# A change to a kernel

A Trainium2 kernel in raw Bass. Each change is traced through the code before it is run; then its result is given, and at the end why.

## The inputs

From the reference program:

~~~python
D_MODEL = 1024
BATCH = 1
SEQ = 512
DEPTH = 2
MEM_LEN = 256
EPS = 1e-6
SSM_HEADS = 16
SSM_HEAD_DIM = 64
D_SSM = SSM_HEADS * SSM_HEAD_DIM
SSM_GROUPS = 4
SSM_STATE = 128
SSM_CONV = 4
SSM_CHUNK = 128
CONV_CH = D_SSM + 2 * SSM_GROUPS * SSM_STATE
MLA_HEADS = 16
QK_NOPE = 64
QK_ROPE = 32
V_DIM = 64
Q_LORA = 384
KV_LORA = 256
D_ATTN = MLA_HEADS * V_DIM
ROPE_THETA = 10000.0
Q_BLOCK = 128
D_MIX = D_SSM + D_ATTN
_O1 = D_SSM
_O2 = _O1 + CONV_CH
_O3 = _O2 + SSM_HEADS
_O4 = _O3 + Q_LORA
_O5 = _O4 + KV_LORA
D_IN = _O5 + QK_ROPE
IN_SPLITS = (_O1, _O2, _O3, _O4, _O5)
MEM_HEADS = 4
MEM_HEAD_DIM = D_MODEL // MEM_HEADS
D_FF = 2816
FFN_CONV = 3
CTX_LEN = 256
GRID_W = 64
N_MIXERS = 3
HEAD_DIM = 64
N_HEADS = D_MODEL // HEAD_DIM
N_KV_HEADS = max(1, N_HEADS // 4)
NA_WIN_H = 8
NA_WIN_W = 16
NA_QCOLS = 16
NA_KCOLS = NA_QCOLS + NA_WIN_W
SWA_RADIUS = 128
D_FF_2 = ((8 * D_MODEL // 3 + 127) // 128) * 128
CONV_W = 3
RMS_EPS = 1e-6
NEG_INF = -1e30
def setup_inputs(seed=0):
    out = dict(first_inputs(seed))
    for name, value in second_inputs(seed + 1).items():
        if name != "x":
            out[name + "_2"] = value
    return out
def setup_inputs(seed=0):
    import zlib
    import numpy as np
    out = dict(_drawn_inputs(seed))
    spreads = {}
    factors = {'ssm_norm': 3.758,
     'q_norm': 4.401,
     'attn_out_norm': 3.351,
     'norm_mem_q': 8.0,
     'norm_mem_kv': 8.0,
     'norm_ffn': 3.464,
     'ffn_conv_b': 3.363,
     'g_attn_2': 8.0,
     'g_ffn_2': 6.501,
     'na_g_q_2': 8.0,
     'na_g_k_2': 8.0,
     'na_rpb_2': 6.698,
     'swa_g_q_2': 8.0,
     'swa_g_k_2': 8.0,
     'swa_sink_2': 8.0,
     'ffn_conv_b_2': 6.983}
    for name, (base, spread) in spreads.items():
        noise = np.random.default_rng([zlib.crc32(name.encode()), seed]).standard_normal(out[name].shape)
        drawn = base * np.exp(spread * noise) if base else spread * noise
        out[name] = jnp.asarray(drawn.astype(out[name].dtype))
    for name, factor in factors.items():
        out[name] = (out[name] * factor).astype(out[name].dtype)
    return out
~~~

## The kernel

This version passes the check below. Parts that the changes do not touch are left out, as marked.

~~~python
from contextlib import ExitStack
import numpy as np
import concourse.bass as bass
from concourse import mybir
F32 = mybir.dt.float32
F32R = mybir.dt.float32r
I32 = mybir.dt.int32
ALU = mybir.AluOpType
ACT = mybir.ActivationFunctionType
AX = mybir.AxisListType
P = 128
SEQ, CTX, DM = 512, 256, 1024
LAYERS = 2
KD = DM // P
# ... lines 15 to 21 left out
QL, KVL = 384 // P, 256 // P
MLA_HEADS, PAIRS = 16, 8
# ... lines 24 to 27 left out
HEADS, HD, KV_HEADS = 16, 64, 4
# ... lines 29 to 31 left out
RING = 4
TILE = 1024
SMALL = QL + KVL + 2
# ... lines 35 to 39 left out
WHOLE = ("mla",)
def linears():
    plan = []
    for l in range(LAYERS):
        plan += [(("small", l), SMALL, KD), (("xbc", l), XBC, KD), (("z", l), KD, KD), (("mla", l), 2 * PAIRS, 0),
# ... lines 45 to 59 left out
class Linear:
    def __init__(self, key, tile0, split0, chunk0, n_m, n_k):
        self.tile0, self.split0, self.chunk0, self.n_m, self.n_k = tile0, split0, chunk0, n_m, abs(n_k)
# ... lines 63 to 65 left out
        self.done = tile0 + self.tiles
        self.pairs = n_k < 0
        self.used, self.used0 = ("tile_used", split0) if self.split else ("raw_used", tile0)
def place_linears():
    at, tile, split, chunk = {}, 0, 0, 0
    for key, n_m, n_k in linears():
        lin = at[key] = Linear(key, tile, split, chunk, n_m, n_k)
        tile += lin.tiles
        split += lin.tiles if lin.split else 0
        assert (tile - split) % RING == 0
        chunk += n_m if n_k else {"mla": 0}.get(key[0], 2 if n_m == 8 else 1)
        lin.freed = chunk
    return at, tile
def columns():
# ... lines 80 to 84 left out
    for l in range(LAYERS):
        for name, k in (("norm_mix", KD), ("conv_w", TAPS * XBC), ("conv_b", XBC), ("dskip", KD), ("ssm_norm", KD),
                        ("q_norm", QL), ("kv_norm", KVL), ("attn_norm", KD), ("mq_norm", KD), ("mkv_norm", KD),
# ... lines 88 to 100 left out
def build(nc, a_stream, a_x, a_mem, a_ctx, a_pos, a_cols, a_const, a_bias, a_mod, a_out):
    L, n_tiles = place_linears()
    COL, n_cols = columns()
    with ExitStack() as stack:
        place = {}
        def sb(name, shape, dt=F32):
            place[name] = nc.sbuf_base
            return stack.enter_context(nc.sbuf_tensor(name, shape, dt))
        def rounded(name, shape):
            return nc.alloc_sbuf_tensor_at(name + "_parts", shape, F32R, offset=place[name])
        def sem(name):
            return stack.enter_context(nc.semaphore(name))
        LINE = 2048
        sb("lead", [P, (LINE - (nc.sbuf_base + 31) // 32 * 32 % LINE) // 4])
        ring = sb("ring", [P, RING, TILE])
        x = sb("x", [P, KD, SEQ])
        h = sb("h", [P, KD, SEQ])
        ctx = sb("ctx", [P, KD, CTX])
        hc = sb("hc", [P, KD, CTX])
        sq = sb("sq", [P, 4, SEQ])
        conv = sb("conv", [P, 4, SEQ])
        rstd = sb("rstd", [P, SEQ])
        lines = sb("lines", [P, 5, SEQ])
        rope_q, rope_kc, rope_ks, var, std = (lines[:, i, :] for i in range(5))
        quarters = sb("quarters", [P, 4, SEQ])
        prob, probT = quarters[:, 0:2, :], quarters[:, 2:4, :]
        ARENA = 23040
        arena = sb("arena", [P, ARENA])
        assert all(place[name] % LINE == 0 for name in ("ring", "x", "h", "ctx", "hc", "sq", "conv", "rstd", "lines", "quarters", "arena"))
# ... lines 130 to 140 left out
        raw2 = sb("raw2", [P, 2, 2])
        esink = sb("esink", [P, 2, 2])
        inv_row = sb("inv_row", [P, P])
        sum_t = sb("sum_t", [P, 2 * QB])
        mixed_t = sb("mixed_t", [P, QB])
        pair_of_ones = sb("pair_of_ones", [P, KD, 2])
        root_t = sb("root_t", [P, QB])
        var_t = sb("var_t", [P, QB])
# ... lines 149 to 157 stand in the diff
            n = int(np.prod(shape))
            assert at + n <= ARENA
            v = of[:, at:at + n]
            return v if len(shape) == 1 else v.rearrange(
                "p (" + " ".join("abc"[:len(shape)]) + ") -> p " + " ".join("abc"[:len(shape)]),
                **{k: s for k, s in zip("abc", shape)})
        def cut_parts(at, *shape):
            return cut(at, *shape, of=arena_parts)
# ... lines 166 to 172 left out
        w_high, w_rest = cut_parts(18432, 2, TILE), cut_parts(20480, 2, TILE)
        small = cut(12288, SMALL, SEQ)
# ... lines 175 to 177 left out
        dt_raw = small[:, QL + KVL, :]
# ... lines 179 to 183 left out
        spare = [t[:, :, :].rearrange("p a b -> p (a b)").rearrange("p (g n) -> p g n", n=SEQ) for t in (ctx, hc)]
# ... lines 185 to 187 left out
        btok = hc[:, 0:6, :].rearrange("p a b -> p (a b)").rearrange("p (g c n) -> p g c n", g=GROUPS, c=3)
        ecs, mdec = sq, conv
        cs_h = [prob[:, 0, 0:512], prob[:, 1, 0:512], probT[:, 0, 0:512], probT[:, 1, 0:512]]
        mod_tile = [spare[0][:, 0:2, :], spare[0][:, 2:4, :], sq[:, 0:2, :], sq[:, 2:4, :]]
# ... lines 192 to 194 left out
        m_h, m_rest = cut_parts(16384, KD, MEM), cut_parts(12288, KD, MEM)
# ... lines 196 to 200 left out
        g_rest = [cut_parts(15360 + 1024 * i, 2, SEQ) for i in range(2)]
        def chunks_at(at):
            return [cut_parts(at + k * SEQ, SEQ) for k in range(KD)]
        last512 = cut_parts(ARENA - SEQ, SEQ)
        rest_mix = [quarters_parts[:, k, :] for k in range(4)] + chunks_at(15872)[:4]
        rest_mq, rest_ffn, rest_ssm = chunks_at(0), chunks_at(FF * SEQ), chunks_at(4096)
        o_high, oc_high, z_high = cut_parts(0, KD, SEQ), cut_parts(16384, KD, CTX), cut_parts(8192, KD, SEQ)
        rest_na = [quarters_parts[:, k, :] for k in range(4)] + [lines_parts[:, k, :] for k in range(3)] + [last512]
        rest_na_ctx = [cut_parts(12288 + k * CTX, CTX) for k in range(KD)]
# ... lines 210 to 215 left out
        v2_shifted = nc.alloc_sbuf_tensor_at("v2_shifted", [P, 3, DM], F32, offset=place["rstd"])
# ... lines 217 to 220 left out
        bias_of = [t[:, :, :].rearrange("p a b -> p (a b)").rearrange("p (a b k) -> p a b k", a=2, b=QB) for t in (sq, conv)]
        S = {}
        for name in ("mem_in", "pos_in", "cols_in", "const_in", "tables_in", "ctx_in", "stored", "tile_used", "lin_free",
                     "sq_ready", "sq_added", "norm_mm", "mixed", "squared_gain", "final_done", "turned_sum", "spread", "var_ready", "std_ready", "newton", "rstd_ready", "normed", "modded",
                     "conv_base", "conv_tap", "xbc_ready", "silu_ready", "glu_ready",
                     "h_half", "h_ready", "raw_half", "raw_used", "tile_half", "half_ready", "rest_ready", "gh_ready", "g_ready", "ang", "trig", "rope_done", "kpe_mul", "kpe_ready", "q_proj", "q_evac", "k_evac", "v_evac", "o_evac",
                     "mla_inv", "mla_pn", "sc_done", "biased", "max_raw", "nm_ready", "p_done", "ri_ready", "pn_done", "pt_done",
                     "pt_ready", "pv_done", "dt_a", "dt_d", "tcol", "xs_t", "xd_evac", "xd2_ready", "b_t", "b_evac", "cb_done",
                     "cb_evac", "csb_done", "ecs_ready", "t_ready", "e_ready", "m_ready", "st_done", "prev_step",
# ... lines 230 to 236 stand in the diff
        mod_landed = [sem(f"mod_landed{i}") for i in range(MOD_TILES)]
        x_in = [sem(f"x_in{k}") for k in range(KD)]
        def wait(eng, name, value):
            if not isinstance(value, int) or value > 0:
                eng.wait_ge(S[name] if isinstance(name, str) else name, value)
        def repeat(eng, count, body, tail=False, head=1):
            for i in range(head if count > 2 else 1):
                body(i)
            if count == 2:
                body(1)
            elif count > 2:
                with eng.Fori(head, count - tail) as i:
                    body(i)
                if tail:
                    body(count - 1)
        norms = []
        class Norm:
            def __init__(self, n_chunks, width, features, exact=False, bank=4, pooled=False, tail=1, halves=True, turned=None, columns=1, slots=conv):
# ... lines 255 to 271 left out
                self.done = self.normed0 + n_chunks
# ... lines 273 to 275 left out
            def rows(self):
                return rstd[:, :self.w] if self.turned is None else ps[:, self.turned, :self.w]
            def stats(self):
                if self.turned is None:
                    return ps[:, self.bank, :self.w], std[:, :self.w], var[:, :self.w], rstd[:, :self.w]
# ... lines 281 to 284 left out
            def ready(self, k):
                return [("normed", self.normed0 + k + 1)]
        def squares_act(act, nm, src, ready, chunks=None, before={}):
            for k in chunks or range(nm.n):
# ... lines 289 to 294 left out
                if k >= 4 and nm.adds:
                    act.wait_ge(S["sq_added"], nm.add0 + max(1, k - 4))
                elif k >= 4:
                    act.wait_ge(S["norm_mm"], nm.mm0 + k - 3)
                act.activation(sq[:, k % 4, :nm.w], src(k), ACT.Square).then_inc(S["sq_ready"], 1)
        def squares_pool(pool, nm, chunks=None):
            for k in chunks or range(1, nm.adds + 1):
                pool.wait_ge(S["sq_ready"], nm.sq0 + k + 1)
                if k == 1:
                    wait(pool, "rstd_ready", nm.i)
                else:
                    pool.wait_ge(S["sq_added"], nm.add0 + k - 1)
                pool.tensor_tensor(std[:, :nm.w], sq[:, 0, :nm.w] if k == 1 else std[:, :nm.w], sq[:, k % 4, :nm.w], ALU.add)\
                    .then_inc(S["sq_added"], 1)
        def norm_pe(pe, nm, only=None):
            wait(pe, "std_ready", nm.i)
            wait(pe, "var_ready", nm.exact0)
            parts = [(std[:, :nm.w], "sq_added", nm.add0 + nm.adds)] if nm.adds else []
            parts += [(sq[:, k % 4, :nm.w], "sq_ready", nm.sq0 + k + 1) for k in range(nm.adds + bool(nm.adds), nm.n)]
# ... lines 314 to 343 left out
        def inverse_dve(dve, nm, spread=True):
# ... lines 345 to 350 left out
            wait(dve, "normed", nm.normed0)
# ... lines 352 to 371 left out
        def scale_dve(dve, nm, src, gain_of, dst, chunks=None, ready=lambda k: ()):
            for k in chunks or range(nm.n):
                for name, value in ready(k):
                    wait(dve, name, value)
                dve.scalar_tensor_tensor(out=dst(k), in0=src(k), scalar=gain_of(k), in1=nm.rows(), op0=ALU.mult,
                                         op1=ALU.mult).then_inc(S["normed" if nm.counted else "final_done"], 1)
# ... lines 378 to 382 left out
        def split_dve(dve, nm, src, gain_of, high, rest, shift=None, moved=None, chunks=None, before=None, inverse=True):
# ... lines 384 to 386 left out
            def scale(k):
                wait(dve, "rest_ready", nm.half0 + k - 3)
                dve.scalar_tensor_tensor(out=slot(nm, k), in0=src(k), scalar=gain_of(k), in1=nm.rows(), op0=ALU.mult,
                                         op1=ALU.mult).then_inc(S["normed"], 1)
            def leave(k):
                dve.wait_ge(S["half_ready"], nm.half0 + k + 1)
                to, top = rest(k), high(k).bitcast(F32)
                if moved:
                    ins = dve.tensor_tensor(to, moved(k), top, ALU.subtract)
                elif shift:
                    ins = dve.scalar_tensor_tensor(out=to, in0=slot(nm, k), scalar=shift(k), in1=top, op0=ALU.add,
                                                   op1=ALU.subtract)
                else:
                    ins = dve.tensor_tensor(to, slot(nm, k), top, ALU.subtract)
# ... lines 401 to 409 left out
        def high_act(act, nm, high, shift=None, moved=None, chunks=None):
            for k in chunks or range(nm.n):
                act.wait_ge(S["normed"], nm.normed0 + k + 1)
# ... lines 413 to 419 left out
                else:
                    act.activation(to, of_, ACT.Copy).then_inc(S["half_ready"], 1)
# ... lines 422 to 425 left out
        def follows(lin, n):
            return all(t < n_tiles and kinds[t].split and (kinds[t] is lin or kinds[t] not in after_attention) for t in range(lin.tile0 + min(n, lin.tiles), lin.tile0 + n + 1))
        splits = [t for t, lin in enumerate(kinds) if lin.split]
        def side_of(lin, i, c, side, tile):
            at = kinds[lin.tile0 + i * 4 + c] if isinstance(i, int) else lin
# ... lines 431 to 433 left out
        def turns(lin, i, c):
            if not isinstance(i, int):
                return False
            n = splits.index(lin.tile0 + i * 4 + c)
            return n >= 2 and kinds[splits[n]].pairs != kinds[splits[n - 2]].pairs
        def high_first(act, lin, i, c):
            if isinstance(i, int) and not follows(lin, i * 4 + c):
                return
            t = lin.tile0 + c
            act.wait_ge(landed[t % RING], i * 16 + 16 * (t // RING + 1))
            wait(act, "tile_used" if turns(lin, i, c) else "tile_half", i * 4 + (lin.split0 + c - 1))
            act.activation(side_of(lin, i, c, 0, w_high[:, t % 2, :]), side_of(lin, i, c, 0, ring[:, t % RING, :]), ACT.Copy)\
               .then_inc(S["h_half"], 1)
        def high_second(act, lin, i, c):
            if isinstance(i, int) and not follows(lin, i * 4 + c):
                return
            t = lin.tile0 + c
# ... lines 451 to 456 left out
        def rest(eng, lin, i, c):
# ... lines 458 to 466 left out
            wait(eng, "raw_used", i * 4 + t)
            eng.tensor_tensor(side_of(lin, i, c, 1, to), side_of(lin, i, c, 1, raw), side_of(lin, i, c, 1, top), ALU.subtract)\
               .then_inc(S["raw_used"], 1)
# ... lines 470 to 475 left out
        def rests(eng, lin, also=None):
# ... lines 477 to 485 left out
        def highs(act, lin, then={}):
# ... lines 487 to 490 left out
        def three(pe, out, w_h, w_r, x_h, x_r, start, stop):
            pe.matmul(out, w_h, x_h, start=start, stop=False)
            pe.matmul(out, w_h, x_r, start=False, stop=False)
            return pe.matmul(out, w_r, x_h, start=False, stop=stop)
        def banks_of(lin, n_tok=4):
# ... lines 496 to 498 left out
        def linear_pe(pe, lin, rhs, width, ready=lambda k: (), hook=None, midway=None, after=None, finish=True, head=1):
# ... lines 500 to 502 left out
            def chunk(i, j):
# ... lines 504 to 509 left out
                for k in range(lin.n_k):
# ... lines 511 to 518 left out
                    elif k % 8 == 4 and lin.split:
                        pe.wait_ge(S["raw_used"], i * u + t + 1)
                    elif k % 8 == 0:
                        pe.wait_ge(landed[t % RING], i * (16 * u * lin.per_m // RING) + 16 * (t // RING + 1))
                    out, block = ps[:, j, :width], slice((k % 8) * P, (k % 8 + 1) * P)
# ... lines 524 to 539 left out
            if lin.n_m >= u:
                repeat(pe, lin.n_m // u, lambda i: step(i, range(u)), head=head)
# ... lines 542 to 549 left out
        def linear_each(eng, lin, op, half=None, tail=False, head=1):
# ... lines 551 to 560 left out
            if lin.n_m >= u:
# ... lines 562 to 564 left out
                repeat(eng, lin.n_m // u, step, tail, head)
            for j in range(lin.n_m % u):
                chunk(lin.n_m // u, j)
        def rows_pe(pe, lin, lhs, n_tok, width, ready=lambda k: (), hook={}, after=None, bank=0):
            per = TILE // width
            for t in range(lin.tiles):
# ... lines 571 to 573 left out
                slot_at = (lin.tile0 + t) % 2
                pe.wait_ge(S["raw_half"], lin.split0 + t + 1)
                for kk in range(per):
                    if kk == per // 2:
                        pe.wait_ge(S["raw_used"], lin.tile0 + t + 1)
                    k = t_in * per + kk
                    part = slice(kk * width, (kk + 1) * width)
# ... lines 581 to 596 left out
        def rows_act(act, lin, n_tok, width, dst, then={}, bank=0):
            per = KD * width // TILE
            for t in range(lin.tiles):
# ... lines 600 to 602 left out
                if t % per == per - 1:
                    act.wait_ge(S["tile_used"], lin.split0 + t + 1)
                    at = bank + t // per * n_tok
                    act.activation(dst(t // per), ps[:, at:at + n_tok, :width], ACT.Copy).then_inc(S["lin_free"], 1)
# ... lines 607 to 619 left out
        def heads_of(a):
            return slice(a * HD, (a + 1) * HD)
# ... lines 622 to 672 left out
        def att_dve(dve, A, p, half, par, first, last, then={}):
            def top(un, u0, n):
                sc = psf[:, A.scores[n % 2]:A.scores[n % 2] + un["w"]]
                c = slice(n % 4, n % 4 + 1)
# ... lines 677 to 685 left out
            def normalise(un, u0, n):
                c = slice(n % 4, n % 4 + 1)
# ... lines 688 to 702 left out
        def att_act(act, A, p, half, par, first, last, then={}):
            def exps(un, u0, n):
                c = slice(n % 4, n % 4 + 1)
# ... lines 706 to 713 left out
            def copy(un, u0, n):
                act.wait_ge(S["pt_done"], u0 + (n + 1))
                wait(act, "pv_done", u0 + (n - 1))
                act.activation(A.probT[:, n % 2, 0:un["w"]], psf[:, A.turned[n % 2]:A.turned[n % 2] + un["w"]], ACT.Copy)\
# ... lines 718 to 739 left out
        INV_NA = LAYERS * MEM_UNITS
        INV_SWA = INV_NA + PAIRS * NA_UNITS
        class MlaUnit:
            def __init__(self, l, p, n):
                self.b, self.a, self.par = n // 2, n % 2, p % 2
                self.u = p * MLA_UNITS + n
                self.at = U_MLA[l] + self.u
                self.head = l * MLA_HEADS + 2 * p + self.a
                self.pair = l * PAIRS + p
                self.w = (self.b + 1) * P
                self.biased = B_MLA[l] + self.u + 1
                self.scores = ps[:, 3 + self.u % 3, 0:self.w]
                self.turned = ps[:, 6 + self.u % 2, 0:self.w]
# ... lines 753 to 758 stand in the diff
            lin = L["mla", l]
            i = l * PAIRS + p
            def tile(which):
                t = lin.tile0 + 2 * par + which
                pe.wait_ge(landed[t % RING], (p - par) * (16 * 2 // RING) + 16 * (t // RING + 1))
# ... lines 764 to 769 stand in the diff
                                   start=k == 0, stop=k == QL - 1)
# ... lines 771 to 776 stand in the diff
                                   start=k == 0, stop=k == KVL - 1)
                mm.then_inc(S["raw_used"], 1)
            def values():
                pe.wait_ge(S["q_evac"], 2 * i + 2)
                w = tile(1)
                for tok in range(QB):
                    for k in range(KVL):
                        mm = pe.matmul(ps[:, 1, tok * P:(tok + 1) * P], small[:, QL + k, tok * P:(tok + 1) * P],
                                       w[:, k * P:(k + 1) * P], start=k == 0, stop=k == KVL - 1)
                mm.then_inc(S["raw_used"], 1)
            return lambda: queries(0), lambda: queries(1), keys, values
        def mla_pe(pe, l):
            units = mla_units(l)
            first = U_MLA[l]
            pe.wait_ge(S["normed"], N[l]["kv"].done)
# ... lines 792 to 796 left out
            pe.wait_ge(S["dt_d"], 15 * (l + 1))
            def scores(un):
                wait(pe, "p_done", un.at - 2 if un.u >= 3 else first)
                if un.b == 0:
                    pe.wait_ge(S["q_evac"], un.head + 1)
                    pe.wait_ge(S["k_evac"], un.pair + 1)
                s = 2 * un.par + un.a
                pe.matmul(un.scores, qT[:, s, un.b * P:un.w], kT[:, s, 0:un.w], start=True, stop=True).then_inc(S["sc_done"], 1)
            def turn(un):
# ... lines 806 to 808 left out
                for kb in range(un.b + 1):
                    kk = slice(kb * P, (kb + 1) * P)
                    mm = pe.transpose(un.turned[:, kk], un.prob[:, kk], ident)
                mm.then_inc(S["pt_done"], 1)
            def values(un, un2):
                pe.wait_ge(S["pt_ready"], un2.at + 1)
                if un.b == 0:
                    pe.wait_ge(S["v_evac"], un.pair + 1)
                    wait(pe, "o_evac", 2 * un.pair)
# ... lines 818 to 837 left out
        def mla_rope_dve(dve, l):
            lo = slice(64, P)
            dve.wait_ge(S["lin_free"], L["small", l].freed)
            if l == 0:
                dve.wait_ge(S["rope_done"], 3)
            dve.tensor_tensor(small[lo, QL + KVL, :], small[lo, QL + KVL, :], rope_kc[lo, :], ALU.mult).then_inc(S["kpe_mul"], 1)
            dve.tensor_tensor(small[lo, QL + KVL + 1, :], small[lo, QL + KVL + 1, :], rope_ks[lo, :], ALU.mult)\
# ... lines 845 to 847 left out
            for s in range(4):
                dve.tensor_tensor(kT[lo, s, :], small[lo, QL + KVL, :], small[lo, QL + KVL + 1, :], ALU.add)\
                   .then_inc(S["kpe_ready"], 1)
        def mla_dve(dve, l):
            units = mla_units(l)
            pn0 = l * PAIRS * MLA_UNITS
            def evac_q(p, a):
                dve.wait_ge(S["q_proj"], 2 * (l * PAIRS + p) + a + 1)
# ... lines 856 to 881 left out
                        evac_q(p + 1, 0)
                elif n == 5 and p + 1 < PAIRS:
                    evac_q(p + 1, 1)
            normalise(units[-2])
            normalise(units[-1])
            out(PAIRS - 1)
        def mla_act(act, l):
            units = mla_units(l)
# ... lines 890 to 896 stand in the diff
                par = p % 2
                act.wait_ge(S["raw_used"], lin.tile0 + p * 2 + 2)
                if p >= 2:
                    act.wait_ge(S["pv_done"], U_MLA[l] + p * MLA_UNITS - MLA_UNITS)
                act.activation(vT[:, par * QB:(par + 1) * QB, :].rearrange("p b (t d) -> p b t d", t=3)[:, :, 0:3:2, :],
                               ps[:, 1, :].rearrange("p (b a d) -> p b a d", b=QB, a=2), ACT.Copy).then_inc(S["v_evac"], 1)
            def exps(un):
                act.wait_ge(S["nm_ready"], un.at + 1)
# ... lines 905 to 907 left out
            def copy(un):
# ... lines 909 to 911 left out
                act.activation(un.probT, un.turned, ACT.Copy).then_inc(S["pt_ready"], 1)
            evac_k(0)
            evac_v(0)
            for un in units:
                p, n = divmod(un.u, MLA_UNITS)
                exps(un)
                if un.u >= 2:
                    copy(units[un.u - 2])
                if n == 6 and p + 1 < PAIRS:
# ... lines 921 to 926 stand in the diff
            wait(pool, "rstd_ready", nm.i)
            def pair(p):
                pool.wait_ge(S["o_evac"], 2 * (l * PAIRS + p + 1))
                if isinstance(p, int) and p == 0:
# ... lines 931 to 940 stand in the diff
        def rope_dve(dve):
            lo = slice(64, P)
            ang, turns, red, sine = rope_tmp(lo)
            dve.wait_ge(S["pos_in"], 16)
            dve.wait_ge(S["cols_in"], 16)
            step = [0]
            def chain(ins):
                step[0] += 1
# ... lines 949 to 953 left out
            chain(dve.tensor_scalar(turns, turns, 12582912.0, None, ALU.subtract))
# ... lines 955 to 970 left out
            dve.tensor_scalar(rope_q[96:P, :], rope_tmp(slice(96, P))[3], cols[96:P, COL["q_sin"]:COL["q_sin"] + 1], MLA_SCALE, ALU.mult, ALU.mult)\
               .then_inc(S["rope_done"], 1)
        def rope_act(act):
            lo = slice(64, P)
# ... lines 975 to 978 left out
        r16 = slice(0, 16)
        def dt_act(act, l):
# ... lines 981 to 989 left out
            def log():
                act.wait_ge(S["dt_d"], d0 + 1)
                act.activation(row_of(4), row_of(3), ACT.Ln).then_inc(S["dt_a"], 1)
            def ends():
                act.wait_ge(S["dt_d"], d0 + 14)
# ... lines 995 to 999 left out
        def dt_dve(dve, l):
            a0, d0 = 9 * l, 15 * l
            def after(k, ins_of):
                wait(dve, "dt_d", d0 + k)
                ins_of().then_inc(S["dt_d"], 1)
# ... lines 1005 to 1007 left out
            after(1, lambda: dve.tensor_scalar(R(5), R(3), 1.0, None, ALU.subtract))
# ... lines 1009 to 1017 left out
            for c in range(QB):
                cc = slice(c * P, (c + 1) * P)
                after(10, lambda: dve.tensor_tensor_scan(row_of(7)[:, cc], ones[r16, :], row_of(2)[:, cc], 0.0, ALU.mult, ALU.add))
            dve.wait_ge(S["tcol"], l + 1)
            dve.tensor_copy(tcols[:, :, :], ps[:, 4, 0:192].rearrange("p (k n) -> p k n", k=3)).then_inc(S["dt_d"], 1)
# ... lines 1023 to 1031 left out
        CC = slice(0, QB)
        def ssd_pe(pe, l):
# ... lines 1034 to 1047 left out
            for g in range(GROUPS):
                if g >= 2:
                    pe.wait_ge(S["cb_evac"], l * GROUPS + g - 1)
                for c in range(QB):
                    cc = slice(c * P, (c + 1) * P)
# ... lines 1053 to 1066 left out
            norm_pe(pe, N[l]["attn"])
            decays(0)
            for g in range(GROUPS):
# ... lines 1070 to 1079 left out
                for q in range(2):
# ... lines 1081 to 1085 left out
                    for c in range(QB):
                        cc = slice(c * P, (c + 1) * P)
# ... lines 1088 to 1093 left out
        def ssd_act(act, l):
            for g in range(GROUPS):
                act.wait_ge(S["b_t"], l * GROUPS + g + 1)
                act.activation(btok[:, g, :, :], ps[:, 2 + g % 2, 0:384].rearrange("p (c n) -> p c n", c=3), ACT.Copy)\
                   .then_inc(S["b_evac"], 1)
            root_act(act, N[l]["attn"])
            for g in range(GROUPS):
# ... lines 1101 to 1103 left out
                for r in range(PER_GROUP):
# ... lines 1105 to 1109 left out
                    for c in range(QB):
                        cc = slice(c * P, (c + 1) * P)
# ... lines 1112 to 1120 left out
        def attention_highs(act, l, g):
            for k in (2 * g, 2 * g + 1):
                act.wait_ge(S["y_evac"], l * KD + k + 1)
                o_high_act(act, O_OUT[l] + k, "normed", N[l]["attn"].normed0 + k + 1, o_high[:, k, :], h[:, k, :])
        def ssd_dve(dve, l):
            dve.wait_ge(S["dt_d"], 15 * (l + 1))
# ... lines 1127 to 1135 left out
            for g in range(GROUPS):
                at = l * SSM_HEADS + g * PER_GROUP
                if g == 0:
                    inverse_dve(dve, N[l]["attn"])
# ... lines 1140 to 1203 left out
        def taps_dve(dve, lin, base0, taps0, width, taps, then=None, half=None, head=1):
# ... lines 1205 to 1220 left out
        def up_act(act, lin, key_w, key_b, base_tap, pair0, width, down, then=None, head=1):
# ... lines 1222 to 1234 left out
        def up_pool(pool, lin, pair0, width, down, split=True, then=None, head=1):
            def pair(i, q):
                if split:
                    rest(pool, lin, i, 2 * q + 2)
                    rest(pool, lin, i, 2 * q + 3)
                pool.wait_ge(S["silu_ready"], pair0 + i * 2 + (q + 1))
                pool.wait_ge(S["lin_free"], lin.chunk0 + i * 4 + (2 * q + 2))
                pool.tensor_tensor(glu[:, i * 2 + q, :width], conv[:, 2 * q, :width], conv[:, 2 * q + 1, :width], ALU.mult)\
                    .then_inc(S["glu_ready"], 1)
                if isinstance(i, int) and i == UP_GROUPS - 1:
                    split_input(pool, down, width, q)
                if then:
                    then(i, q)
# ... lines 1248 to 1255 left out
        PAIRS_G = FF // 2
        def down_pe(pe, key, width, ready, hook={}):
            lin = L[key]
            for n in range(lin.tiles):
                half, pair = divmod(n, PAIRS_G)
# ... lines 1261 to 1265 left out
                for m in range(4):
                    if m == 2:
                        mm.then_inc(S["tile_half"], 1)
                        pe.wait_ge(S["raw_used"], lin.tile0 + n + 1)
                    for kk in range(2):
# ... lines 1271 to 1273 left out
                        block = slice(kk * 512 + m * P, kk * 512 + (m + 1) * P)
# ... lines 1275 to 1279 left out
        def down_tiles(lin, eng, body, used=True):
# ... lines 1281 to 1284 left out
        def g_high_act(act, key, pair0, width, n):
            if n < L[key].tiles:
                pair, t = n % PAIRS_G, (L[key].tile0 + n) % 2
                act.wait_ge(S["glu_ready"], pair0 + 2 * pair + 2)
                if n > 1:
                    act.wait_ge(S["tile_used"], L[key].split0 + n - 1)
                act.activation(g_high[t][:, :, :width], glu[:, 2 * pair:2 * pair + 2, :width], ACT.Copy).then_inc(S["gh_ready"], 1)
        def split_input(eng, key, width, n):
            if n < L[key].tiles:
                pair, t = n % PAIRS_G, (L[key].tile0 + n) % 2
                eng.wait_ge(S["gh_ready"], D_AT[key] + n + 1)
                eng.tensor_tensor(g_rest[t][:, :, :width], glu[:, 2 * pair:2 * pair + 2, :width],
                                  g_high[t][:, :, :width].bitcast(F32), ALU.subtract).then_inc(S["g_ready"], 1)
# ... lines 1298 to 1338 left out
        def residual_dve(dve, lin, to, width, gate=None, then=None, half=None):
# ... lines 1340 to 1420 left out
        def copy_act(act, lin, to, width, func=ACT.Copy, scale=1.0, then={}):
# ... lines 1422 to 1427 left out
        def o_high_act(act, at, evac, value, to, of_):
            act.wait_ge(S[evac], value)
            act.activation(to, of_, ACT.Copy).then_inc(S["o_high"], 1)
        def o_rest_dve(dve, at, top, to, of_):
            dve.wait_ge(S["o_high"], at + 1)
            dve.tensor_tensor(to, of_, top.bitcast(F32), ALU.subtract).then_inc(S["o_rest"], 1)
        def out_tile(n):
            return n // 8 * 4 + n % 4, n % 8 >= 4
        def out_pe(pe, l, hook={}):
            lin = L["out", l]
            wait(pe, "lin_free", lin.chunk0)
            for n in range(lin.tiles):
# ... lines 1440 to 1444 left out
                for k in range(KD):
# ... lines 1446 to 1450 left out
                    if k == 4:
                        mm.then_inc(S["tile_half"], 1)
                        pe.wait_ge(S["raw_used"], t + 1)
                    block = slice(k * P, (k + 1) * P)
# ... lines 1455 to 1483 left out
        def mem_dve(dve, l):
            def out(hd):
                at = 2 * (hd % 2)
                dve.wait_ge(S["mo_high"], l * MEM_HEADS + hd + 1)
                dve.tensor_tensor(h_parts[:, 2 * hd:2 * hd + 2, :], ps[:, at:at + 2, :], o_high[:, 2 * hd:2 * hd + 2, :].bitcast(F32),
                                  ALU.subtract).then_inc(S["mo_evac"], 1)
            att_dve(dve, mem_pass(l), 0, 0, 0, True, True, {QB * hd + 7: lambda hd=hd: out(hd) for hd in range(MEM_HEADS - 1)})
            out(MEM_HEADS - 1)
        def mem_act(act, l):
            def out(hd):
                act.wait_ge(S["pv_done"], U_MEM[l] + (hd + 1) * QB)
                at = 2 * (hd % 2)
                act.activation(o_high[:, 2 * hd:2 * hd + 2, :], ps[:, at:at + 2, :], ACT.Copy).then_inc(S["mo_high"], 1)
            att_act(act, mem_pass(l), 0, 0, 0, True, True, {QB * hd + 6: lambda hd=hd: out(hd) for hd in range(MEM_HEADS - 1)})
            out(MEM_HEADS - 1)
        N = []
        for l in range(LAYERS):
            N.append(dict(mix=Norm(KD, SEQ, DM, True, bank=0, tail=4, turned=4), q=Norm(QL, SEQ, QL * P, True, halves=False),
                          kv=Norm(KVL, SEQ, KVL * P, True, bank=5, halves=False),
# ... lines 1503 to 1519 left out
        def qk_pe(pe, key, rhs, width, ready=lambda k: (), also=None, after=None, midway=None, finish=True):
            q0 = QK_AT[key]
            def hook(i, j):
# ... lines 1523 to 1526 left out
                pe.matmul(ps[:, 4 + j % 2, :width], K("blocks"), sq[:, j, :width], start=True, stop=True).then_inc(S["qsq_mm"], 1)
# ... lines 1528 to 1531 left out
        def qk_act(act, key, width, scaled):
            q0 = QK_AT[key]
            scale, bias = (1.0, "hd_eps") if scaled else (1.0 / HD, "eps")
            def op(i, j, m):
                if not (isinstance(i, int) and i == 0):
                    act.wait_ge(S["qsq_mm"], q0 + i * 4 + (j - 3))
                act.activation(sq[:, j, :width], ps[:, j, :width], ACT.Square).then_inc(S["qsq_ready"], 1)
# ... lines 1539 to 1543 left out
        def qk_dve(dve, key, width, dst, gain_of, then=None, half=None):
            q0 = QK_AT[key]
            def op(i, j, m):
                dve.wait_ge(S["lin_free"], L[key].chunk0 + m)
                dve.wait_ge(S["qstd_ready"], q0 + m + 1)
                dve.reciprocal(rstd[:, :width], root_of[j % 2][:, :width]).then_inc(S["qrstd_ready"], 1)
# ... lines 1550 to 1587 left out
        def duo_pe(pe, D):
# ... lines 1589 to 1605 left out
            def values(n):
# ... lines 1607 to 1609 left out
                block = D.blocks[v]
# ... lines 1611 to 1623 left out
            N = len(D.units)
# ... lines 1625 to 1638 left out
        def duo_exps_act(act, D, n):
# ... lines 1640 to 1642 left out
            wait(act, "ri_ready", D.inv0 + un.block - 1)
# ... lines 1644 to 1647 left out
        def duo_copy_act(act, D, n):
            act.wait_ge(S["pt_done"], D.u0 + n + 1)
            if n >= len(D.probT):
                wait(act, "pv_done", D.v0 + D.units[n - len(D.probT)].block + 1)
            act.activation(D.cut(D.probT, n), D.turned(n), ACT.Copy).then_inc(S["pt_ready"], 1)
        def duo_out_dve(dve, D, v):
            block, at = D.blocks[v], D.inv0 - INV_NA + v + 1
# ... lines 1655 to 1658 left out
            dve.tensor_tensor(block.to, block.view(psf[:, VALUES:VALUES + P]), block.view(inv_row[:, :]), ALU.mult).then_inc(S[D.evac], 1)
# ... lines 1660 to 1684 left out
        NA = Duo(U_NA, INV_NA, na_blocks(), na_prob, na_probT, "na_evac", [("lin_free", L["v", 0].chunk0 + 1)],
# ... lines 1686 to 1702 left out
        def na_dve(dve):
            added = [0]
            def top(n):
# ... lines 1706 to 1713 left out
                dve.tensor_reduce(top2[:, un.block % 2, un.c], NA.scores(n), AX.X, ALU.max, negate=True).then_inc(S["nm_ready"], 1)
# ... lines 1715 to 1720 left out
            N = len(NA.units)
# ... lines 1722 to 1733 left out
        def na_act(act):
            def high_of_pair(p, context):
                to, of_ = (oc_high, hc) if context else (o_high, h)
                done = (4, 6) if p else (6, 4)
                o_high_act(act, O_NA + p * 2 + context, "na_evac", p * NA_UNITS + done[context], to[:, p, :], of_[:, p, :])
            N = len(NA.units)
# ... lines 1740 to 1772 left out
        def swa_blocks():
            out = []
            for p in range(PAIRS):
                kv = p // 2
# ... lines 1777 to 1790 left out
        SWA = Duo(U_SWA, INV_SWA, swa_blocks(), swa_prob, swa_probT, "swa_evac",
# ... lines 1792 to 1795 left out
        def swa_dve(dve):
# ... lines 1797 to 1824 left out
            N, per = len(SWA.units), len(SWA.units) // PAIRS
# ... lines 1826 to 1835 left out
        def swa_act(act):
            def high_of_pair(p):
                o_high_act(act, O_SWA + p, "swa_evac", (p + 1) * SWA_UNITS, o_high[:, p, :], h[:, p, :])
            N, per = len(SWA.units), len(SWA.units) // PAIRS
# ... lines 1840 to 1909 left out
        block = stack.enter_context(nc.Block())
        @block.sync
        def _(sp):
            for k in range(0, KD, 2):
                sp.dma_start(x[:, k, :], a_x[:, k, :]).then_inc(x_in[k], 16)
            for t in range(RING):
                sp.dma_start(ring[:, t, :], a_stream[t]).then_inc(landed[t], 16)
            full = n_tiles // RING
            with sp.Fori(1, full) as i:
                for j in range(RING):
                    sp.wait_ge(S["raw_used"], i * RING + (j - RING + 1))
                    sp.dma_start(ring[:, j, :], a_stream[i * RING + j]).then_inc(landed[j], 16)
            for t in range(full * RING, n_tiles):
                sp.wait_ge(S["raw_used"], t - RING + 1)
                sp.dma_start(ring[:, t % RING, :], a_stream[t]).then_inc(landed[t % RING], 16)
# ... lines 1925 to 2004 left out
        def _(dve):
# ... lines 2006 to 2045 left out
            dve.tensor_scalar(nsink[:, :], cols[:, COL["sink"]:COL["sink"] + HEADS], -1.0, None, ALU.mult).then_inc(S["nsink_ready"], 1)
            for l in range(LAYERS):
                n = N2[l]
                if l == 0:
# ... lines 2050 to 2063 left out
                    def normed(i, j):
# ... lines 2065 to 2087 left out
        def _(act):
# ... lines 2089 to 2095 left out
            for l in range(LAYERS):
# ... lines 2097 to 2155 left out
                else:
                    def load_context():
                        act.wait_ge(S["mod_ready"], LAYERS * MOD_GROUPS)
                        act.dma_start(ctx[:, :, :], a_ctx).then_inc(S["ctx_in"], 16)
# ... lines 2160 to 2299 left out
def pack_stream(a):
# ... lines 2301 to 2316 left out
        put(("small", l), tiles_of(np.concatenate([w[:, o[2]:o[3]], w[:, o[3]:o[4]], a_blk, b_blk], 1)))
# ... lines 2318 to 2336 left out
    for l in range(LAYERS):
        w = (a["na_w_qkv_2"] if l == 0 else a["swa_w_qkv_2"])[0]
        kv = HEADS * HD if l == 0 else KV_HEADS * HD
# ... lines 2340 to 2436 left out
def kernel(**inputs):
# ... lines 2438 to 2452 left out
    done = run_bass_kernel_spmd(nc, [{"in_" + name: v for name, v in arrays.items()}], core_ids=[0])
    y = done.results[0]["out_y"]
    return np.ascontiguousarray(y.transpose(2, 1, 0).reshape(1, SEQ, DM))
~~~

## The check

Each version is built for the chip and then run in the instruction-level simulator with its race detector on. The run must end, and the outputs must be finite and agree with the reference within bounds. A version can fail by a data race, a semaphore race, a deadlock, NaN or inf, wrong values, a read of memory that it has not written, or a refusal by the build. The simulator fills memory that was never written with NaN and refuses most reads of bytes that still belong to an earlier tile.

## Change 1, to the kernel above

~~~diff
--- before.py
+++ after.py
@@ -149,9 +149,9 @@
         inv_t = sb("inv_t", [P, 2, QB])
         decay_a = sb("decay_a", [16, 1])
         nsink = sb("nsink", [P, HEADS])
-        h_parts, hc_parts = rounded("h", [P, KD, SEQ]), rounded("hc", [P, KD, CTX])
+        h_parts, ctx_parts, hc_parts = rounded("h", [P, KD, SEQ]), rounded("ctx", [P, KD, CTX]), rounded("hc", [P, KD, CTX])
         quarters_parts, lines_parts = rounded("quarters", [P, 4, SEQ]), rounded("lines", [P, 5, SEQ])
-        arena_parts = rounded("arena", [P, ARENA])
+        arena_parts, sq_parts, rstd_parts = rounded("arena", [P, ARENA]), rounded("sq", [P, 4, SEQ]), rounded("rstd", [P, SEQ])
         ps = stack.enter_context(nc.psum_tensor("ps", [P, 8, 512], F32))
         psf = ps[:, :, :].rearrange("p b n -> p (b n)")
         def cut(at, *shape, of=arena):
@@ -230,7 +230,7 @@
                      "cs_ready", "y_done", "y_evac", "yz_ready", "cond_ready", "mod_step", "mod_summed",
                      "mod_ready", "gain_ready", "qsq_ready", "qsq_mm", "qstd_ready", "qrstd_ready", "rot_mm",
                      "rot_cos", "rot_sin", "roped", "shifted", "inv_spread", "inv_row", "sink_exp", "sum_ready", "mo_evac", "na_evac", "swa_evac", "o_high", "o_rest", "mo_high",
-                     "nsink_ready"):
+                     "nsink_ready", "k_proj", "lat_high", "lat_rest", "mw_high", "mw_rest"):
             S[name] = sem(name)
         landed = [sem(f"landed{i}") for i in range(RING)]
         bias_in = [sem(f"bias_in{i}") for i in range(2)]
@@ -753,6 +753,38 @@
                 self.prob = conv[:, self.u % 4, 0:self.w]
                 self.probT = quarters[:, self.u % 4, 0:self.w]
                 self.c = slice(self.u % 4, self.u % 4 + 1)
+        FIRST_SPLIT = 2
+        pairs_of = lambda t: [t[:, 2 * i:2 * i + 2, :].rearrange("p a b -> p (a b)") for i in range(4)]
+        lat_spaces = pairs_of(ctx_parts) + [sq_parts[:, k, :] for k in range(4)] + [cut_parts(21504 + k * SEQ, SEQ) for k in range(2)]
+        lat_high, lat_rest = lat_spaces[:QL + KVL], lat_spaces[QL + KVL:]
+        mw_space = hc_parts[:, 0:6, :].rearrange("p a b -> p (a b)")
+        SECTIONS = [(0, QL * P), (QL * P, 2 * QL * P), (2 * QL * P, (2 * QL + KVL) * P)]
+        mw_high = [mw_space[:, 0:QL * P], mw_space[:, 2 * QL * P:3 * QL * P], rstd_parts[:, 0:KVL * P]]
+        mw_rest = [mw_space[:, QL * P:2 * QL * P], mw_space[:, 3 * QL * P:4 * QL * P], rstd_parts[:, KVL * P:2 * KVL * P]]
+        def mw_count(l, p, section, n=2):
+            return (l * (PAIRS - FIRST_SPLIT) + p - FIRST_SPLIT) * n + section + 1
+        def lat_high_act(act, l, k):
+            if k == 0:
+                act.wait_ge(S["normed"], N[l]["kv"].done)
+                act.wait_ge(S["dt_d"], 15 * (l + 1))
+            act.activation(lat_high[k], small[:, k, :], ACT.Copy).then_inc(S["lat_high"], 1)
+        def mw_high_act(act, l, p, section):
+            t = L["mla", l].tile0 + 2 * p
+            if section == 0:
+                act.wait_ge(landed[t % RING], 16 * (t // RING + 1))
+            if p > FIRST_SPLIT:
+                if section < 2:
+                    act.wait_ge(S["q_proj"], 2 * (l * PAIRS + p - 1) + section + 1)
+                else:
+                    act.wait_ge(S["k_proj"], l * (PAIRS - FIRST_SPLIT) + p - FIRST_SPLIT)
+            act.activation(mw_high[section], ring[:, t % RING, slice(*SECTIONS[section])], ACT.Copy).then_inc(S["mw_high"], 1)
+        def mla_rests_pool(pool, l, p):
+            t = L["mla", l].tile0 + 2 * p
+            for section in range(len(SECTIONS)):
+                pool.wait_ge(S["mw_high"], mw_count(l, p, section, len(SECTIONS)))
+                if section == 2:
+                    pool.wait_ge(S["raw_used"], t)
+                pool.tensor_tensor(mw_rest[section], ring[:, t % RING, slice(*SECTIONS[section])], mw_high[section].bitcast(F32), ALU.subtract)                    .then_inc(S["raw_used" if section == 2 else "mw_rest"], 1)
         def mla_units(l):
             return [MlaUnit(l, p, n) for p in range(PAIRS) for n in range(MLA_UNITS)]
         def mla_project(pe, l, p, par):
@@ -764,6 +796,14 @@
                 return ring[:, t % RING, :]
             def queries(a):
                 wait(pe, "v_evac" if a else "k_evac", i)
+                if p >= FIRST_SPLIT:
+                    pe.wait_ge(S["lat_rest"], (l + 1) * (QL + KVL))
+                    pe.wait_ge(S["mw_rest"], mw_count(l, p, a))
+                    for k in range(QL):
+                        block = slice(k * P, (k + 1) * P)
+                        mm = three(pe, ps[:, a, :], mw_high[a][:, block], mw_rest[a][:, block], lat_high[k], lat_rest[k], k == 0, k == QL - 1)
+                    mm.then_inc(S["q_proj"], 1)
+                    return
                 w = tile(0)
                 for k in range(QL):
                     mm = pe.matmul(ps[:, a, :], w[:, (a * QL + k) * P:(a * QL + k + 1) * P], small[:, k, :],
@@ -771,6 +811,13 @@
                 mm.then_inc(S["q_proj"], 1)
             def keys():
                 pe.wait_ge(S["q_evac"], 2 * i + 1)
+                if p >= FIRST_SPLIT:
+                    pe.wait_ge(S["raw_used"], lin.tile0 + 2 * p + 1)
+                    for k in range(KVL):
+                        block = slice(k * P, (k + 1) * P)
+                        mm = three(pe, ps[:, 0, :], mw_high[2][:, block], mw_rest[2][:, block], lat_high[QL + k], lat_rest[QL + k], k == 0, k == KVL - 1)
+                    mm.then_inc(S["k_proj"], 1)
+                    return
                 w = tile(0)
                 for k in range(KVL):
                     mm = pe.matmul(ps[:, 0, :], w[:, (2 * QL + k) * P:(2 * QL + k + 1) * P], small[:, QL + k, :],
@@ -890,7 +937,10 @@
             lin = L["mla", l]
             def evac_k(p):
                 par = p % 2
-                act.wait_ge(S["raw_used"], lin.tile0 + p * 2 + 1)
+                if p >= FIRST_SPLIT:
+                    act.wait_ge(S["k_proj"], l * (PAIRS - FIRST_SPLIT) + p - FIRST_SPLIT + 1)
+                else:
+                    act.wait_ge(S["raw_used"], lin.tile0 + p * 2 + 1)
                 act.activation(kT[0:64, 2 * par, :], ps[0:64, 0, :], ACT.Copy)
                 act.activation(kT[0:64, 2 * par + 1, :], ps[64:P, 0, :], ACT.Copy).then_inc(S["k_evac"], 1)
             def evac_v(p):
@@ -921,6 +971,10 @@
                     evac_k(p + 1)
                 elif n == 7 and p + 1 < PAIRS:
                     evac_v(p + 1)
+                if p == 0 and n < QL + KVL:
+                    lat_high_act(act, l, n)
+                if n >= QL + KVL and p + FIRST_SPLIT < PAIRS:
+                    mw_high_act(act, l, p + FIRST_SPLIT, n - QL - KVL)
             copy(units[-2])
             copy(units[-1])
         def mla_squares_pool(pool, nm, l):
@@ -931,10 +985,16 @@
                     pool.tensor_tensor(std[:, :], h[:, p, :], h[:, p, :], ALU.mult).then_inc(S["sq_added"], 1)
                 else:
                     pool.wait_ge(S["sq_added"], nm.add0 + p)
-                    pool.tensor_tensor(sq[:, 0, :], h[:, p, :], h[:, p, :], ALU.mult).then_inc(S["sq_ready"], 1)
+                    pool.tensor_tensor(var[:, :], h[:, p, :], h[:, p, :], ALU.mult).then_inc(S["sq_ready"], 1)
                     pool.wait_ge(S["sq_ready"], nm.sq0 + p)
-                    pool.tensor_tensor(std[:, :], std[:, :], sq[:, 0, :], ALU.add).then_inc(S["sq_added"], 1)
-            repeat(pool, PAIRS, pair)
+                    pool.tensor_tensor(std[:, :], std[:, :], var[:, :], ALU.add).then_inc(S["sq_added"], 1)
+            for k in range(QL + KVL):
+                pool.wait_ge(S["lat_high"], l * (QL + KVL) + k + 1)
+                pool.tensor_tensor(lat_rest[k], small[:, k, :], lat_high[k].bitcast(F32), ALU.subtract).then_inc(S["lat_rest"], 1)
+            for p in range(PAIRS):
+                if p + FIRST_SPLIT < PAIRS:
+                    mla_rests_pool(pool, l, p + FIRST_SPLIT)
+                pair(p)
         posi = cut(8192, SEQ).bitcast(I32)
         def rope_tmp(rows_of):
             return [cut(8704 + n * SEQ, SEQ)[rows_of, :] for n in range(4)]
~~~

### Trace

1. Hunks in order.
   - Hunk 1 adds F32R views `ctx_parts`, `sq_parts`, `rstd_parts` at existing offsets, so no new SBUF.
   - Hunk 2 adds semaphores `k_proj`, `lat_high`, `lat_rest`, `mw_high`, `mw_rest`.
   - Hunk 3 adds the split buffers (ctx, sq, arena 21504 onward, hc 0:6, rstd) and the helpers on ACT and Pool.
   - Hunks 4 and 5 send PE `queries` and `keys` for p >= 2 through `three`, into banks 0 and 1.
   - Hunk 6 moves the wait in `evac_k` to `k_proj` for p >= 2.
   - Hunk 7 puts the ACT copies in the unit loop.
   - Hunk 8 moves the Pool squares from `sq[:, 0]` to `var`, adds the Pool subtractions and unrolls the pair loop.

2. Shapes. ctx is [128, 8, 256], and four pairs of two chunks give four 512-wide pieces. With four sq rows and two arena pieces that is 10 spaces. QL + KVL = 5, so `lat_high` is ctx pieces 0..3 plus sq 0, and `lat_rest` is sq 1..3 plus arena 21504 and 22016, ending at 22528 <= 23040. hc 0:6 is 1536 elements = 4 x 384. rstd holds 2 x 256 = 512. The ring sections are 0..384, 384..768 and 768..1024, exactly one tile. Nothing in `lat_*` overlaps `mw_*`.

3. Legality. ACT copies F32 into F32R, and Pool subtracts SBUF operands into F32R, the pattern of the existing `rest`. Pool touches no PSUM here. Each matmul writes 512 fp32, one 2 KiB bank, which is the Trainium skill's PSUM limit. In `three`, start is set only on the first product at k == 0 and stop only on the last at the last k, so accumulation is sound: 9 products for queries, 6 for keys. The omitted rest x rest product is second order, as in the other split linears.

4. Latent copies. Are the target bytes still being read? In `mla_act`, `exps(un)` runs first, and its `nm_ready` wait follows DVE's maximum of the first scores on PE. PE's z matmuls are issued before those scores, and the Trainium skill states that matmuls complete in program order. So z has left w_rest slot 1 (20480 + 1024 = 21504 onward). `lat_high_act` also waits for `normed` at kv done and for `dt_d` 15(l+1). The q and kv norms have then finished with small, rstd and their squares. Copies k = 0..4 fall at p = 0, n = 0..4. Pool waits for `lat_high` l*5+k+1 before each subtraction. PE waits for `lat_rest` (l+1)*5, which covers both halves. The tables match.

5. Weight counters. Pair 2 of layer 0: `mw_high` counts are 1, 2, 3 and `mw_rest` 1, 2. PE asks for (0+0)*2+a+1 = 1, 2. Pair 5: `mw_high` 10, 11, 12; PE asks for 7, 8. Pair 7: 16, 17, 18; PE asks for 11, 12. Layer 1 pair 2: 19, 20, 21; PE asks for 13, 14. ACT produces these at n = 5, 6, 7 of p = 0..5, so pairs 2..7, six per layer. They agree.

6. Reuse of `mw_*`. For pair 3, section 0 waits for `q_proj` 2*2+1 = 5, pair 2's first query; section 1 waits for 6; section 2 waits for `k_proj` 1, pair 2's keys. PE had waited for Pool's subtraction before those matmuls, so both the reader and Pool's old write are behind. Layer 1 pair 3 asks for `k_proj` 7: six from layer 0 plus one. Pair 2 has no such wait; in layer 1 PE's last reads of its buffers are older than the scores, and `dt_d` covers the dt rows in hc. rstd is covered by the kv `normed` wait. The later hc writer, `btok`, needs `b_t` from PE after MLA.

7. Ring slot and `raw_used`. Let T = tile0. Pair 2's first tile is t = T+4. Its DMA needs `raw_used` t-3 = T+1, which is keys(0). Pair 1's values raise the count to T+4; Pool's section 2 waits for t = T+4 and raises it to T+5. PE keys waits for T+5, then values raises it to T+6. Pair 7: Pool waits for T+14, giving T+15, then PE gives T+16. Each increment is ordered with the next although the engines alternate. Can SP reload while ACT or Pool still reads? Pool section 2 waited for all three `mw_high` counts, and sections 0 and 1 precede it on Pool. By the skill's completion rule the increment comes when all eight cores are done, each taking its share in order. The reload is safe.

8. The landed wait is made only at section 0. Sections 1 and 2 follow it on the same ACT stream, and the next landing in that slot needs Pool's increment, so the value cannot be overtaken.

9. Deadlock. Pool order is five subtractions, rests(2), pair(0), rests(3), pair(1), rests(4). rests(2) needs ACT at p = 0, n = 5..7 and values(1), which are projected during pair 0 (`evac_v(p + 1)` at n = 7). pair(0) needs `o_evac` 2, pair 0's output, and stands behind rests(2). rests(3) needs ACT in pair 1. Its section 0 at n = 5 needs queries(0) of pair 2, which waits only for earlier Pool work. At n = 6, `evac_k(2)` comes before section 1 and already demands the keys, which PE issues after both queries. rests(4) sits after pair(1), whose output comes early in pair 2, while pair 4 is projected in pair 3. No cycle shows. PE's exact placement of the projections is left out.

10. `evac_k`. For p >= 2 `raw_used` T+2p+1 now comes from Pool before the matmul, so the old wait would have raced. The new wait asks for `k_proj` l*6+p-1, the keys matmul itself: pair 2 gives 1, pair 7 gives 6, layer 1 pair 2 gives 7. `queries(0)` of the next pair still waits for `k_evac`, which protects bank 0.

11. Squares in `var`. Pool first waits for `rstd_ready` nm.i, so the kv inverse is over. The rope rows are lines 0..2, var is line 3 and std line 4. Pair p >= 1 writes var after `sq_added` nm.add0+p, so the earlier add has read it. The add waits for `sq_ready` nm.sq0+p, the same count as before. `norm_pe` takes std after all adds, so the next var writer is later still.

12. Remaining lifetimes. ctx and hc serve as `spare`, and `mod_tile` uses ctx and sq. `load_context` writes ctx in layer 1 by DMA; its position against MLA is left out, as are the arena cuts for qT, kT and vT and the users of `spare`. The later user of w_rest slot 1, the out linear, comes on Pool after pair(7), whose `o_evac` is raised after keys(7), the last latent matmul.

13. Weighing. Every printed counter, slot and reuse closes. The riskiest access is the Pool and ACT writing of borrowed ctx, hc and arena bytes. On the PE side it is closed by the order after `exps`, together with the `normed` and `dt_d` waits; data held in ctx across MLA would give wrong values, and no printed line shows any. The forecast is a pass, with the unseen users of ctx and hc as the residual risk.

Verdict before the run: it passes the check (chance of passing: 75 in 100).

### Result

The version passed the check. It also gave the right result on a Trainium2 chip.

## Why change 1 passed

A near version failed with a data race:

~~~text
RaceCondition: Single-core race (core 0)
READ(sq_parts_55) without proper synchronization with prior op WRITE(sq) which is Pool instruction #85, but this READ is only synchronized with Pool instructions through #84.
Prior Instruction I-30806 :  PL TensorTensor wait:S[sq_added]>=5 out=[dt.float32@sq_set:[[2048, 128], [1, 512]]] in=[dt.float32@h_set+512:[[4096, 128], [1, 512]], dt.float32@h_set+512:[[4096, 128], [1, 512]]] op=AluOpType.mult  update:S[sq_ready]++1
[cut]
~~~

From that version to this one:

~~~diff
--- before.py
+++ after.py
@@ -986,7 +986,7 @@
                 else:
                     pool.wait_ge(S["sq_added"], nm.add0 + p)
-                    pool.tensor_tensor(sq[:, 0, :], h[:, p, :], h[:, p, :], ALU.mult).then_inc(S["sq_ready"], 1)
+                    pool.tensor_tensor(var[:, :], h[:, p, :], h[:, p, :], ALU.mult).then_inc(S["sq_ready"], 1)
                     pool.wait_ge(S["sq_ready"], nm.sq0 + p)
-                    pool.tensor_tensor(std[:, :], std[:, :], sq[:, 0, :], ALU.add).then_inc(S["sq_added"], 1)
+                    pool.tensor_tensor(std[:, :], std[:, :], var[:, :], ALU.add).then_inc(S["sq_added"], 1)
             for k in range(QL + KVL):
                 pool.wait_ge(S["lat_high"], l * (QL + KVL) + k + 1)
~~~

The easiest place to break was sq row 0. `lat_spaces` gives four ctx pieces and then the sq rows, so `lat_high[4]` is `sq_parts[:, 0, :]`. `keys` reads it as `lat_high[QL + k]` at k = 1 for every pair from 2 to 7. The Pool squares run between those pairs, so their scratch must lie elsewhere. `pool.tensor_tensor(var[:, :], h[:, p, :], h[:, p, :], ALU.mult)` keeps it in var, which no latent piece uses.

The near version wrote `sq[:, 0, :]` there. Its message names that write: h at +512 is chunk 1, so p = 1, and `sq_added` >= 5 fits add0 = 4. PE was ordered only through Pool #84. That is likely the last subtraction of `mla_rests_pool` for pair 3, issued just before `pair(1)`, which makes the unordered reader likely `keys` of pair 3. Ordering alone would not have helped: the square destroys latent data that later pairs still need (values not run).

The deciding rule comes from the code: one buffer cannot hold data live to pair 7 and per-pair scratch. The message confirms the missing order. Inside Pool, `sq_added` and `sq_ready` order each reuse of var.

The trace in hindsight. The forecast was right. Step 2 placed `lat_high` in "ctx pieces 0..3 plus sq 0", and step 11 checked the new var scratch. Neither joined the two: that the old `sq[:, 0, :]` would have overwritten a live latent piece went unstated, so the main risk was closed only in part.

Step 9 is false in "waits only for earlier Pool work": `queries(0)` of pair 2 also has `wait(pe, "k_evac", i)`, value 2 in layer 0, from ACT's evacuation of pair 1. That was already issued, so no cycle follows. The other numbers recount correctly.

Steps 4, 6, 9 and 12 rest partly on left-out lines: earlier PE order, projection placement, and users of ctx, hc and arena. The simulator pass settles those doubts for the simulator; on the chip one right result is shown.

To carry over. When a change parks long-lived data in a borrowed scratch buffer, list every remaining writer of each borrowed row on all engines, and check that each moves elsewhere, is ordered before the data are parked, or runs after the last read.
